# A change to a kernel

A Trainium2 kernel in raw Bass. Each change is traced through the code before it is run; then its result is given, and at the end why.

## The inputs

From the reference program:

~~~python
D_MODEL = 1024
BATCH = 1
SEQ = 512
DEPTH = 2
HEAD_DIM = 64
D_MIX = D_MODEL
DN_HEADS = 6
DN_WIDTH = DN_HEADS * HEAD_DIM
FX_HEADS = 6
FX_WIDTH = FX_HEADS * HEAD_DIM
POOL_GROUPS = 4
POOL_WIDTH = D_MIX - DN_WIDTH - FX_WIDTH
POOL_GROUP_DIM = POOL_WIDTH // POOL_GROUPS
POOL_WINDOWS = (2, 4, 8, 16)
CONV_WIDTH = 4
DN_CHUNK = 64
FX_BLOCK = 128
D_FF = 2816
N_EXPERTS = 8
TOP_K = 2
D_FF_EXPERT = 1536
N_DENSE = (DEPTH + 1) // 2
N_MOE = DEPTH // 2
EPS = 1e-6
N_IN = 4 * DN_WIDTH + 2 * DN_HEADS + 3 * FX_WIDTH + FX_HEADS + POOL_WIDTH
F32 = jnp.float32
DEPTH_2 = 1
CHUNK = 64
N_MEM = 256
A_HEADS = 8
A_HEAD_DIM = 64
A_WIDTH = A_HEADS * A_HEAD_DIM
DECAY_LORA = 64
AAA_LORA = 64
GATE_LORA = 128
LNX_EPS = 64e-5
B_BLOCKS = 8
B_WIDTH = 512
B_BLOCK_DIM = B_WIDTH // B_BLOCKS
B_CONV = 4
LRU_C = 8.0
X_HEADS = 4
X_HEAD_DIM = D_MODEL // X_HEADS
FFN_CONV = 3
NORM_EPS = 1e-6
RWKV_COLS = 3 * A_WIDTH + DECAY_LORA + AAA_LORA + GATE_LORA
_drawn_inputs = setup_inputs
def setup_inputs(seed=0):
    out = dict(first_inputs(seed))
    for name, value in second_inputs(seed + 1).items():
        if name != "x":
            out[name + "_2"] = value
    return out
def setup_inputs(seed=0):
    import zlib
    import numpy as np
    out = dict(_drawn_inputs(seed))
    spreads = {}
    factors = {'fx_qnorm': 3.849,
     'fx_knorm': 3.444,
     'b_in_2': 2.725,
     'k_k_2': 8.0,
     'k_a_2': 3.254,
     'lnx_g_2': 4.09,
     'lnx_b_2': 8.0,
     'conv_b_b_2': 3.892,
     'b_rg_a_2': 8.0,
     'b_rg_x_2': 8.0,
     'norm_x_g_2': 8.0,
     'norm_mem_g_2': 7.849,
     'ffn_conv_b_2': 33.618,
     'norm_ffn_g_2': 8.0}
    for name, (base, spread) in spreads.items():
        noise = np.random.default_rng([zlib.crc32(name.encode()), seed]).standard_normal(out[name].shape)
        drawn = base * np.exp(spread * noise) if base else spread * noise
        out[name] = __import__('jax').numpy.asarray(drawn.astype(out[name].dtype))
    for name, factor in factors.items():
        out[name] = (out[name] * factor).astype(out[name].dtype)
    return out
~~~

## The kernel

This version passes the check below. Parts that the changes do not touch are left out, as marked.

~~~python
import math
from contextlib import ExitStack
import concourse.bass as bass
from concourse import mybir
F32 = mybir.dt.float32
F32R = mybir.dt.float32r
ALU = mybir.AluOpType
ACT = mybir.ActivationFunctionType
AX = mybir.AxisListType
P = 128
T = 512
D = 1024
DT = D // P
TT = T // P
HD = 64
# ... lines 16 to 31 left out
def turn_identity(m, pe, out, n):
    for _ in range(n):
        pe.transpose(out, m.ident[:, :], m.ident[:, :])
# ... lines 35 to 38 left out
    def sb(self, name, shape, dt=F32):
        self.tensors += 1
        return self.enter_context(self.nc.sbuf_tensor(f"{self.what}_{self.tensors}_{name}", shape, dt))
    def banks(self):
        return self.m.all_banks
    def sem(self, name):
        s = self.m.free_sems.pop() if self.m.free_sems else self.nc.alloc_semaphore(f"{name}_{self.what}_{len(self.sems)}")
        self.sems.append(s)
        return s
# ... lines 48 to 55 left out
class Part:
    def __init__(self, sync=None, gpsimd=None, tensor=None, scalar=None, vector=None, start=None, first_tap=None, taps=None,
                 squares=None, sums=None, root=None, scaled=None, steps=None, opened=None):
        self.sync, self.gpsimd, self.tensor, self.scalar, self.vector = sync, gpsimd, tensor, scalar, vector
        self.start, self.first_tap, self.taps, self.squares, self.sums = start, first_tap, taps, squares, sums
        self.root, self.scaled, self.steps, self.opened = root, scaled, steps, opened
# ... lines 62 to 93 left out
    total = sum(len(names) * n for names, _, n, _, _ in params)
    stages = -(-total // P)
    m.early = Early(m, EARLY_AT)
    m.ident = persist.sb("ident", [P, P])
    m.ones = persist.sb("ones", [P, P])
# ... lines 99 to 111 left out
        ps = ph.banks()
        zeroed, filled, const, masked = ph.sem("zeroed"), ph.sem("filled"), ph.sem("const"), ph.sem("masked")
        x_landed = [ph.sem(f"x_landed{t}") for t in range(TT)]
        turned, copied_even, copied_odd = ph.sem("turned"), ph.sem("copied_even"), ph.sem("copied_odd")
# ... lines 116 to 182 left out
    def __init__(self, m, ph, ps, x, gain, hi, lo, n=T, full=None, rstd=None, keep=None):
# ... lines 184 to 255 left out
        self.tiles, self.hi, self.lo = tiles, hi, lo
# ... lines 257 to 293 left out
        self.rooted, self.scaled, self.rounded, self.done = (ph.sem(f"z_{n}") for n in ("rooted", "scaled", "rounded", "done"))
# ... lines 295 to 297 left out
        act.activation(self.logs, self.logs, ACT.Exp, scale=-0.5).then_inc(self.rooted, 1)
# ... lines 299 to 336 left out
        self.after, self.tiles_a_group = after, tiles_a_group
# ... lines 338 to 347 left out
        tiles = self.half(q)
# ... lines 349 to 355 left out
    pairs = groups // 2
# ... lines 357 to 376 left out
        ps = ph.banks()
        landed = [[ph.sem(f"landed{s}{q}") for q in range(2)] for s in range(2)]
        first = first and first(ph, ps[:, 7:8])
        rounded, split, full, taken = (ph.sem(s) for s in ("rounded", "split", "full", "taken"))
# ... lines 381 to 401 left out
        def place(j, i, k):
            job = jobs[j]
            slot = (group0[j] + k) % 2
            return slot, i * 2 + (group0[j] + k), [
                i * (16 * job.loads[q]) + (land0[j][slot][q] + 16 * job.loads[q] * (k // 2 + 1)) for q in range(2)]
        def bank(j, k):
            return 4 * ((group0[j] + k) % 2)
# ... lines 409 to 450 left out
        def walk(eng, split_group, empty, before, then, at_first, after_second, extra, opened=None):
# ... lines 452 to 683 left out
    scaled, silu_done, h_done, h_rounded = (ph.sem(n) for n in ("scaled", "silu_done", "h_done", "h_rounded"))
# ... lines 685 to 713 left out
    gate, up, down = m.ins["ffn_gate"][0], m.ins["ffn_up"][0], m.ins["ffn_down"][0]
    half = 11
# ... lines 716 to 725 left out
    m.before = persist.sb("before", [P, CH])
# ... lines 727 to 736 left out
    for base, step, mult in ((0, 1, -HD), (HD - 1, -1, HD)):
# ... lines 738 to 745 left out
    def step(ins):
        nonlocal n
        n += 1
        ins.then_inc(done, 1)
        pool.wait_ge(done, n)
    def keep(view, base, pattern, mult, op=ALU.is_ge, fill=0.0):
        step(pool.affine_select(out=view, in_=view, compare_op=op, fill=fill, base=base, pattern=pattern,
                                channel_multiplier=mult))
# ... lines 754 to 756 left out
        for half in halves:
# ... lines 758 to 760 left out
    for half in halves:
# ... lines 762 to 768 left out
        for half in halves:
# ... lines 770 to 778 left out
    H, pairs = r.heads, r.heads // 2
# ... lines 780 to 784 left out
        ps = ph.banks()
# ... lines 786 to 973 left out
    pairs = r.heads // 2
# ... lines 975 to 978 left out
        ps = ph.banks()
# ... lines 980 to 1098 left out
def turn_part(m, ph, ps, pairs, n=T, banks=8):
    nt = n // P
    tiles = [(src, dst, tile) for src, dst, k in pairs for tile in range(k)]
    turned, kept = ph.sem("turned"), ph.sem("kept")
# ... lines 1103 to 1109 left out
    def vector(dve):
        for k, (_, dst, tile) in enumerate(tiles):
            dve.wait_ge(turned, k + 1)
            dve.tensor_copy(dst[:, :, tile * P:(tile + 1) * P],
                            ps[:, k % banks, 0:n].rearrange("p (t n) -> p t n", t=nt)).then_inc(kept, 1)
    return Part(tensor=tensor, vector=vector)
def turn_phase(m, pairs, n=T):
# ... lines 1117 to 1134 left out
    return Job(groups, nf, load, hi if hi is not None else m.act_hi, lo if lo is not None else m.act_lo, dve, n=more.get("n", T))
def add_job(m, w, ps, nf=2):
# ... lines 1137 to 1156 left out
        ps = ph.banks()
# ... lines 1158 to 1160 left out
        rounded, split, full, taken = (ph.sem(s) for s in ("rounded", "split", "full", "taken"))
# ... lines 1162 to 1167 left out
        N = len(halves)
        bank = lambda g: 4 * (g % 2)
        early_landed = m.early.sent
        landed_by, total = [], [0, 0, 0]
# ... lines 1172 to 1301 left out
    sq_q, sq_k, spare = three(s["a_flat"][:, :]), three(s["z_flat"][:, :]), three(s["bd_flat"][:, :])
# ... lines 1303 to 1308 left out
    row = [ph.sb(f"row{q}", [P, T]) for q in range(2)]
# ... lines 1310 to 1314 left out
    (tap, conv, silu, squared, summed, logged, rooted, normed) = (
        ph.sem(n) for n in ("tap", "conv", "silu", "squared", "summed", "logged", "rooted", "normed"))
    (fsquared, fsummed, flogged, frooted, fnormed) = (
        ph.sem(n) for n in ("fsquared", "fsummed", "flogged", "frooted", "fnormed"))
    g_act, g_dve, rows_done, spread, made, turned, kept = (
        ph.sem(n) for n in ("g_act", "g_dve", "rows_done", "spread", "made", "turned", "kept"))
# ... lines 1321 to 1323 left out
    consts, landed, pooled, p_full, p_kept = (ph.sem(n) for n in ("consts", "landed", "pooled", "p_full", "p_kept"))
# ... lines 1325 to 1377 left out
    def keep(act, n, dst, p, bank=7):
# ... lines 1379 to 1499 left out
    steps = [0]
    def step(dve, ins):
        steps[0] += 1
        ins.then_inc(pooled, 1)
        dve.wait_ge(pooled, steps[0])
    def means(dve, j):
        src, into, other = xp[:, j], spare[:, 0], spare[:, 1]
# ... lines 1507 to 1514 left out
        for rows, total in ((slice(0, HD), into), (slice(HD, P), src)):
# ... lines 1516 to 1594 left out
    def turn(pe, src, p, bank=7):
# ... lines 1596 to 1664 left out
    return Part(sync=sync, gpsimd=gpsimd, scalar=scalar, vector=vector, tensor=tensor, start=start)
def forget_attention_part(m, ph, ps, r, fx, masked):
    H, PIECES = 6, 6 * TT
    q, k, v, v_tok, o_t, q_even, k_even = fx.q, fx.k, fx.v, fx.v_tok, fx.o, fx.q_even, fx.k_even
    prob, prob_t = (m.nc.alloc_sbuf_tensor_at(m.name(n), [P, DT, T], F32, offset=at) for n, at in (("prob", m.hi_at), ("prob_t", m.lo_at)))
    top, total = ph.sb("top", [P, 2, TT]), ph.sb("total", [P, 2, TT])
    v_turned, v_kept, even_copied, even_own, odd_own, odd_keys = (
        ph.sem(s) for s in ("v_turned", "v_kept", "even_copied", "even_own", "odd_own", "odd_keys"))
    scored, causal, topped, exped, inverse, normed, turned, kept, out_full, out_kept = (
        ph.sem(s) for s in ("scored", "causal", "topped", "exped", "inverse", "normed", "turned", "kept", "out_full", "out_kept"))
# ... lines 1675 to 1752 left out
    def scalar(act, n):
        if n == -2:
            copy_even(act, 0)
        if n == -1:
            for p in range(3):
# ... lines 1758 to 1763 stand in the diff
            if h >= 2:
                act.wait_ge(turned, TT * (h - 1))
                act.wait_ge(normed, TT * (h - 1))
            w = (i + 1) * P
            act.activation(prob[:, TT * (h % 2) + i, 0:w], ps[:, 4 + n % 2, 0:w], ACT.Exp, bias=top[:, h % 2, i:i + 1],
                           accum_out=total[:, h % 2, i:i + 1]).then_inc(exped, 1)
# ... lines 1770 to 1778 left out
                copy_even(act, p)
# ... lines 1780 to 1791 stand in the diff
            last = ps[:, 4 + n % 2, i * P:(i + 1) * P]
            dve.tensor_tensor(last, last, m.causal[:, :], ALU.add).then_inc(causal, 1)
            dve.wait_ge(causal, n + 1)
            if n >= 2 * TT:
                dve.wait_ge(exped, n - 2 * TT + 1)
            dve.tensor_reduce(top[:, h % 2, i:i + 1], ps[:, 4 + n % 2, 0:(i + 1) * P], AX.X, ALU.max, negate=True).then_inc(topped, 1)
        if n > LAG + 2 and (n - LAG - 2) % (2 * TT) == 0:
            pair = (n - LAG - 2) // (2 * TT) - 1
            dve.wait_ge(out_full, pair + 1)
            dve.tensor_copy(o_t[:, pair, :], ps[:, 7, :]).then_inc(out_kept, 1)
    part = Part(gpsimd=gpsimd, tensor=tensor, scalar=scalar, vector=vector)
    part.STEPS = PIECES + LAG + 3
    part.exped, part.kept, part.out_kept, part.PIECES, part.PAIRS = exped, kept, out_kept, PIECES, H // 2
    return part
def dn_core_phase(m, layer, r, fx, ready, then):
    nc = m.nc
    pairs, L = 3, 6
    with Phase(m, "core") as ph:
# ... lines 1810 to 1812 left out
        own = lambda p, k: (x, xt)[k][0:HD, p].rearrange("p k t n -> p (k t n)")
        ps = ph.banks()
# ... lines 1815 to 1817 left out
        low, exped = ph.sem("low"), ph.sem("exped")
# ... lines 1819 to 1823 left out
        weighed, squared, summed, logged, rounded, split = (
# ... lines 1825 to 1869 left out
        def _(pe):
# ... lines 1871 to 1963 left out
            for c in range(NCH):
                t, o = c // 2, (c % 2) * CH
                if c == 0:
# ... lines 1967 to 1974 stand in the diff
                if c == NCH - 1:
                    break
                attention.tensor(pe, SCAN + 2 * c)
# ... lines 1978 to 1985 stand in the diff
                attention.tensor(pe, SCAN + 2 * c + 1)
# ... lines 1987 to 2180 left out
            r.last = s.sb("last", [P, 3, NCH])
# ... lines 2182 to 2211 left out
EXPERTS = 8
QUAD = P // 4
SLOTS = P + QUAD
ITEMS = (2 * T + EXPERTS * (SLOTS - 1)) // SLOTS
ITEM_COLS = 16
PICKED = 2 * P
ROUTE_AT = 181_248
class Route:
    EARLY = 6
    GAIN = "norm2_1"
    def __init__(self, m):
# ... lines 2223 to 2225 left out
        self.squared, self.added, self.weighted = (m.nc.alloc_semaphore(f"route_{n}") for n in ("squared", "added", "weighted"))
# ... lines 2227 to 2243 left out
        def vector(dve, j, group):
            if group >= 1:
                dve.wait_ge(job.taken, job.base + group)
                for k in (2 * group - 2, 2 * group - 1):
                    self.weigh(dve, k)
# ... lines 2249 to 2251 left out
        return Part(tensor=lambda pe, j, group, f: None, scalar=scalar, vector=vector, gpsimd=gpsimd)
def route_phase(m, route, x_tok, x_rows, place, lists, table, slots, spare, piece):
    nc = m.nc
    E, N = EXPERTS, ITEM_COLS
    assert ITEMS <= N
    with Phase(m, "route") as ph:
# ... lines 2258 to 2264 stand in the diff
        ints, more_ints = ph.sb("ints", [P, P], mybir.dt.int32), ph.sb("more_ints", [P, 4, QUAD], mybir.dt.int32)
        rows_i, first_i = ph.sb("rows_i", [P, N], mybir.dt.int32), ph.sb("first_i", [P, 1], mybir.dt.int32)
        own_i = ph.sb("own_i", [P, TT, N], mybir.dt.int32)
# ... lines 2268 to 2273 stand in the diff
        mine, shift, before = (ph.sb(n, [P, N]) for n in ("mine", "shift", "before"))
# ... lines 2275 to 2290 stand in the diff
        def _(pool):
            pool.iota(ints[:, :], [[1, P]], base=1, channel_multiplier=0).then_inc(consts, 1)
            pool.iota(more_ints[:, :, :], [[0, 4], [1, QUAD]], base=P + 1, channel_multiplier=0).then_inc(consts, 1)
            pool.iota(rows_i[:, :], [[1, N]], base=0, channel_multiplier=0).then_inc(consts, 1)
            pool.iota(first_i[:, :], [[0, 1]], base=0, channel_multiplier=1).then_inc(consts, 1)
            pool.iota(own_i[:, :, :], [[P, TT], [0, N]], base=0, channel_multiplier=1).then_inc(consts, 1)
# ... lines 2297 to 2305 left out
        def _(sp):
            for t in range(TT):
                sp.wait_ge(kept, 2 * t + 2)
                sp.dma_start(x_rows[t * P:(t + 1) * P, :], x_tok[:, t, :]).then_inc(stored, 16)
            sp.wait_ge(stored, 16 * TT)
        @block.scalar
# ... lines 2312 to 2320 stand in the diff
                    t, half = pieces[n]
                    act.wait_ge(turned, n + 1)
# ... lines 2323 to 2329 stand in the diff
            act.activation(chosen_t[0:E, :], ps[0:E, 7, :], ACT.Copy).then_inc(chosen_kept, 1)
            act.wait_ge(t_full, 3)
            act.wait_ge(filled, 5)
            act.activation(tall[PROB, :], ps[0:E, 1, :], ACT.Copy).then_inc(prob_kept, 1)
# ... lines 2334 to 2338 left out
        def _(pe):
            def turn(n):
# ... lines 2341 to 2343 left out
                for k in range(4):
                    last = pe.transpose(ps[:, 2 + n % RING, k * P:(k + 1) * P], h[:, 4 * half + k, t * P:(t + 1) * P], m.ident[:, :])
                last.then_inc(turned, 1)
            pe.wait_ge(m.early.landed, w_landed)
# ... lines 2348 to 2366 stand in the diff
                    last = pe.transpose(ps[0:E, b, t * P:(t + 1) * P], src[:, t, :], m.ident[:, :])
                last.then_inc(t_full, 1)
            pe.wait_ge(chosen_kept, 1)
            pe.matmul(ps[0:E, 7, :], m.upto[0:E, 0:E], chosen_t[0:E, :], start=True, stop=True).then_inc(nth_full, 1)
            pe.wait_ge(v_done, STEPS["tiles"])
# ... lines 2372 to 2377 stand in the diff
            for t in range(TT):
                last = pe.matmul(ps[:, 1, t * 3 * N:(t + 1) * 3 * N], tall[0:DEEP, t * P:(t + 1) * P],
                                 wide[0:DEEP, :, :].rearrange("p a n -> p (a n)"), start=True, stop=True)
            last.then_inc(made, 1)
            pe.matmul(ps[0:1, 7, 0:N], expert[0:E, :], wide[0:E, 0, :], start=True, stop=True)
            pe.matmul(ps[0:1, 7, N:N + 1], m.ones[0:E, 0:1], tiles[0:E, :], start=True, stop=True).then_inc(made, 1)
        @block.vector
        def _(dve):
            n = 0
            def step(ins):
                nonlocal n
                n += 1
                ins.then_inc(v_done, 1)
                dve.wait_ge(v_done, n)
            for k in LATE:
# ... lines 2393 to 2427 stand in the diff
            step(dve.tensor_reduce(chosen[:, :, :], above[:, :, :, :], AX.X, ALU.add))
            step(dve.tensor_scalar(chosen[:, :, :], chosen[:, :, :], 2.0, None, ALU.is_lt))
            dve.wait_ge(exped, 1)
            step(dve.tensor_tensor(prob[:, :, :], prob[:, :, :], chosen[:, :, :], ALU.mult))
            step(dve.tensor_reduce(top[:, :], prob[:, :, :], AX.X, ALU.add))
# ... lines 2433 to 2438 stand in the diff
            step(dve.tensor_reduce(tiles[0:E, :], more[0:E, :], AX.X, ALU.add))
# ... lines 2440 to 2445 stand in the diff
            step(dve.tensor_scalar(mine[0:E, :], item[0:E, :], end[0:E, :], None, ALU.is_lt))
            step(dve.tensor_scalar(before[0:E, :], item[0:E, :], begin[0:E, :], None, ALU.is_ge))
            for q, rows in enumerate((RUN, PROB, NTH)):
                step(dve.tensor_tensor(wide[rows, q, :], mine[0:E, :], before[0:E, :], ALU.mult))
# ... lines 2450 to 2460 left out
def experts_phase(m, x_rows, y_rows, place, lists, table, slots, spare, piece, then):
    nc = m.nc
    PAIRS = 3
    A, B = 2 * PAIRS, 4
# ... lines 2465 to 2469 left out
        for half in group:
# ... lines 2471 to 2478 left out
    gate, up = (i_[n].rearrange("o e (k p) f -> p (o e) k f", p=P) for n in ("moe_gate", "moe_up"))
# ... lines 2480 to 2482 left out
    with Phase(m, "experts") as ph:
# ... lines 2484 to 2500 left out
        ps = ph.banks()
# ... lines 2502 to 2520 left out
        def _(sp):
            def load(i, v, e):
                c = v % U
                for q in range(2):
# ... lines 2525 to 2531 left out
                    else:
                        half, part = down_units[c - A]
# ... lines 2534 to 2723 left out
        def _(pe):
# ... lines 2725 to 2731 left out
            def turn_rows(n):
# ... lines 2733 to 2737 left out
                for d in range(DT):
                    last = pe.transpose(ps[:, 3, d * QUAD:(d + 1) * QUAD], xg_o[:, d * P:(d + 1) * P], m.ident[0:QUAD, 0:QUAD])
                last.then_inc(xg_turned, 1)
            pe.nop().then_inc(used, 2)
# ... lines 2742 to 2750 stand in the diff
                    pe.wait_ge(h_done, i * PAIRS + (j + 2))
                    pe.wait_ge(ht_done, i * PAIRS + (j + 1))
# ... lines 2753 to 2757 left out
                def rest_of_slots(v, x, first, begin, end):
                    kt = DT if v < A else 6
                    bank = 4 + (v % 2 if v < A else down_units[v - A][0])
# ... lines 2761 to 2768 left out
                def place_in(v):
                    if v < A:
                        return 0, True, True
                    part = down_units[v - A][1]
                    return 6 * part, part == 0, part == 1
                for v in range(U):
# ... lines 2775 to 2782 left out
                    else:
                        half, part = down_units[v - A]
# ... lines 2785 to 2827 left out
def moe_phase(m, route, then):
    x_rows = m.nc.dram_tensor("x_rows", [T, D], F32).ap()
    y_rows = m.nc.dram_tensor("y_rows", [3 * T, D], F32).ap()
    with Phase(m, "moe") as s:
        place, lists = s.sb("place", [P, TT, ITEM_COLS]), s.sb("lists", [P, TT, ITEM_COLS, 3])
        table, slots = s.sb("table", [1, ITEM_COLS + 1], mybir.dt.int32), s.sb("slots", [P, PICKED])
        spare, piece = s.sb("spare", [P, 2]), s.sb("piece", [P, 2])
# ... lines 2835 to 2838 left out
class SideTiles:
    def __init__(self, m, gain, rstd, weights, rows, at):
        place = lambda name, shape, offset: m.nc.alloc_sbuf_tensor_at(m.name(name), shape, F32, offset=offset)
# ... lines 2842 to 2847 left out
        self.landed, self.stored = ([m.nc.alloc_semaphore(f"{n}{q}") for q in range(2)] for n in ("side_landed", "side_stored"))
        self.weighted, self.full, self.kept, self.scaled = (
            m.nc.alloc_semaphore(n) for n in ("side_weighted", "side_full", "side_kept", "side_scaled"))
# ... lines 2851 to 2860 left out
    def tensor(self, pe, ps, n, steps=range(DT)):
# ... lines 2862 to 2879 left out
def rg_part(m, ph, ps, px, py, hi, lo, rg_w, gx, mult, lora_kept):
    i = m.ins
    N = 4
    wa, wx = rg_w
    xb, ga = (ph.sb(n, [P, N, T]) for n in ("xb", "ga"))
    lam, neg = ph.sb("lam", [P, N]), ph.sb("neg", [P, N])
    gelu, out, landed, conv, lam_a, lam_v, full, sig, v_done, a_done = (
        ph.sem(s) for s in ("gelu", "out", "landed", "conv", "lam_a", "lam_v", "full", "sig", "v_done", "a_done"))
# ... lines 2888 to 2891 left out
    bank = lambda n: n % 6
    def tensor(pe, n):
# ... lines 2894 to 2897 left out
        if n < 6:
            pe.wait_ge(lora_kept, n + 7)
# ... lines 2900 to 2908 stand in the diff
        act.wait_ge(lam_a, 1)
        act.activation(lam[:, :], lam[:, :], ACT.Exp, scale=-1.0).then_inc(lam_a, 1)
        act.wait_ge(lam_a, 2)
        act.activation(lam[:, :], lam[:, :], ACT.Ln, bias=m.ones[:, 0:1]).then_inc(lam_a, 1)
# ... lines 2913 to 2941 left out
    def start(dve):
        for j in range(N):
            dve.tensor_scalar(xb[:, j, :], px[:, j, :], col(m, "conv_b_w_3", j), col(m, "conv_b_b", j), ALU.mult,
                              ALU.add).then_inc(conv, 1)
            for s in range(1, 4):
# ... lines 2947 to 2952 stand in the diff
        dve.tensor_tensor(neg[:, :], lam[:, :], neg[:, :], ALU.subtract).then_inc(lam_v, 1)
# ... lines 2954 to 2961 left out
    def vector(dve):
        n = 1
        def step(ins):
            nonlocal n
            n += 1
            ins.then_inc(v_done, 1)
            dve.wait_ge(v_done, n)
        dve.wait_ge(v_done, 1)
        dve.wait_ge(a_done, 2 * N + 3)
        step(dve.tensor_tensor(mult[:, :, :], mult[:, :, :], px[:, :, :], ALU.mult))
        step(dve.memset(mult[:, :, 0:1], 1.0))
        step(dve.tensor_tensor(xb[:, :, :], xb[:, :, :], mult[:, :, :], ALU.mult))
        dve.wait_ge(gelu, 1)
        for j in range(N):
            step(dve.tensor_tensor_scan(px[:, j, :], ga[:, j, :], xb[:, j, :], 0.0, ALU.mult, ALU.add))
            step(dve.tensor_tensor(xb[:, j, :], px[:, j, :], py[:, j, :], ALU.mult))
        for j in range(N):
# ... lines 2979 to 2985 stand in the diff
    d = m.nc.alloc_sbuf_tensor_at(m.name("shift_d"), [P, 4, T], F32, offset=at)
# ... lines 2987 to 2989 left out
    def vector(dve, j, g):
        if (j, g) not in hooks:
            return
        n = hooks.index((j, g))
        tiles = parts[n]
        first, count = tiles[-1], len(tiles)
        if n == 0:
            dve.wait_ge(job.biased, N)
        else:
            dve.wait_ge(mixed, sum(len(t) for t in parts[:n]))
        x = rw[:, first:first + count]
        dve.tensor_tensor(d[:, 0:count, 1:T], x[:, :, 0:T - 1], x[:, :, 1:T], ALU.subtract).then_inc(diff, 1)
        dve.tensor_scalar(d[:, 0:count, 0:1], x[:, :, 0:1], -1.0, None, ALU.mult).then_inc(diff, 1)
        dve.wait_ge(diff, 2 * n + 2)
        for tile in tiles:
            dve.scalar_tensor_tensor(out=rw[:, tile, :], in0=d[:, tile - first, :], scalar=col(m, "mu_shift", tile), in1=rw[:, tile, :],
                                     op0=ALU.mult, op1=ALU.add).then_inc(mixed, 1)
# ... lines 3007 to 3011 left out
    return Part(tensor=lambda pe, j, g, f: None, scalar=scalar, vector=vector, gpsimd=lambda pool: None)
def rg_and_keys_phase(m, px, py, hi, lo, rw, side, lora, ld, a, g, rg_w, gx, mult, kk, b, bonus):
    with Phase(m, "rg") as ph:
        ps = ph.banks()
# ... lines 3016 to 3022 stand in the diff
            rg.sync(sp)
# ... lines 3024 to 3050 left out
        def _(act):
            up.scalar(act)
            rg.scalar(act, lambda act, n: side.keep(act, ps, n), keys)
            decays.scalar(act)
            side.keep(act, ps, 6)
# ... lines 3056 to 3063 stand in the diff
            keys.products(dve)
            rg.vector(dve)
            keys.bonus(dve)
class LoraWeights:
    def __init__(self, m, at):
# ... lines 3069 to 3071 left out
        self.landed = m.nc.alloc_semaphore("lora_landed")
    def load(self, sp):
        i = self.m.ins
        sp.dma_start(self.wa[0:HD, :], i["w_lora_up_2"][0]).then_inc(self.landed, 16)
        sp.dma_start(self.wa[HD:P, :], i["a_lora_up_2"][0]).then_inc(self.landed, 16)
# ... lines 3077 to 3087 stand in the diff
            lhs, rhs = ((wa[0:HD, cols], rw[0:HD, 12, :]), (wa[HD:P, cols], rw[HD:P, 12, :]), (wg[:, cols], rw[:, 13, :]))[q]
# ... lines 3089 to 3123 stand in the diff
    def __init__(self, m, ph, ps, rw, a, kk, b, bonus_rows):
        self.m, self.r, self.k, self.a, self.kk, self.b, self.rows = m, rw[:, 0:4], rw[:, 4:8], a, kk, b, bonus_rows
        self.one_less = ph.sb("one_less", [P, 4])
        self.sums = ps[:, self.BANK0:self.BANK0 + 4, :]
        self.done, self.rooted, self.summed = (ph.sem(n) for n in ("keys_done", "keys_rooted", "keys_summed"))
# ... lines 3129 to 3132 left out
    def step(self, dve, ins):
        self.n += 1
        ins.then_inc(self.done, 1)
        dve.wait_ge(self.done, self.n)
# ... lines 3137 to 3167 left out
        self.step(dve, dve.scalar_tensor_tensor(out=kk[:, :, :], in0=kk[:, :, :], scalar=-2.0 ** 15, in1=self.rows[:, :, :],
                                                op0=ALU.mult, op1=ALU.mult))
        self.step(dve, dve.scalar_tensor_tensor(out=self.b[:, :, :], in0=kk[:, :, :], scalar=-1.0, in1=self.a[:, :, :],
                                                op0=ALU.mult, op1=ALU.mult))
# ... lines 3172 to 3183 left out
def rw_scale_part(m, ph, rw, run, e, kk, b, bd, kd, last):
    N = 4
    r, k = rw[:, 0:4], rw[:, 4:8]
    v_done = ph.sem("v_done")
    chunks = lambda x: x.rearrange("p j (c t) -> p j c t", t=CH)
    def vector(dve):
        n = 0
        def step(ins):
            nonlocal n
            n += 1
            ins.then_inc(v_done, 1)
            dve.wait_ge(v_done, n)
        later = chunks(kk[:, :, :])[:, :, :, 1:CH].rearrange("p j c t -> p (j c) t")
        before = chunks(e[:, :, :])[:, :, :, 0:CH - 1].rearrange("p j c t -> p (j c) t")
        step(dve.tensor_tensor(later, later, before, ALU.mult))
        step(dve.tensor_copy(last[:, :, :], e[:, :, CH - 1:T:CH]))
        step(dve.tensor_tensor(b[:, :, :], b[:, :, :], run[:, :, :], ALU.mult))
        step(dve.tensor_tensor(k[:, :, :], k[:, :, :], run[:, :, :], ALU.mult))
        step(dve.tensor_tensor(r[:, :, :], r[:, :, :], e[:, :, :], ALU.mult))
        for j in range(N):
            end = last[:, j, :].unsqueeze(2).to_broadcast([P, NCH, CH])
            step(dve.tensor_tensor(chunks(bd[:, :, :])[:, j], chunks(b[:, :, :])[:, j], end, ALU.mult))
            step(dve.tensor_tensor(chunks(kd[:, :, :])[:, j], chunks(k[:, :, :])[:, j], end, ALU.mult))
    return Part(vector=vector, steps=v_done)
def rw_scale_and_turn_phase(m, rw, run, e, kk, b, bd, kd, v, r, side):
    N = 4
    with Phase(m, "rw_scale") as ph:
        ps = ph.banks()
        scale = rw_scale_part(m, ph, rw, run, e, kk, b, bd, kd, r.last)
        turned, kept = ph.sem("turned"), ph.sem("kept")
        block = ph.enter_context(m.nc.Block())
        tiles = [(v, r.v_tok, j, 0) for j in range(N)] + [(kk, r.a_tok, j, 1) for j in range(N)]
# ... lines 3216 to 3250 left out
ASIDE_BANKS = (2, 3, 6, 7)
# ... lines 3252 to 3325 left out
    def vector(dve, job, group):
        if (job, group) == (0, -1):
            for j in range(N):
                dve.wait_ge(summed, j + 1)
                dve.scalar_tensor_tensor(out=y[:, j, :], in0=bank(j), scalar=-1.0 / HD, in1=y[:, j, :], op0=ALU.mult,
                                         op1=ALU.add).then_inc(centred, 1)
        if (job, group) == (0, 1):
            for j in range(N):
                dve.wait_ge(rooted, j + 1)
                dve.scalar_tensor_tensor(out=y[:, j, :], in0=y[:, j, :], scalar=col(m, "lnx_g", j), in1=sq[:, j, :],
                                         op0=ALU.mult, op1=ALU.mult).then_inc(normed, 1)
            for j in range(N):
                dve.wait_ge(weighed, j + 1)
                dve.wait_ge(normed, j + 1)
                dve.scalar_tensor_tensor(out=y[:, j, :], in0=y[:, j, :], scalar=col(m, "lnx_b", j), in1=v[:, j, :],
                                         op0=ALU.add, op1=ALU.add).then_inc(shifted, 1)
            for j in range(N):
                dve.wait_ge(shifted, j + 1)
                dve.tensor_tensor(y[:, j, :], y[:, j, :], g[:, j, :], ALU.mult).then_inc(gated, 1)
        if (job, group) == (0, 2):
            for j in range(N):
                dve.wait_ge(rounded, j + 1)
                dve.tensor_tensor(lo[:, j, :], y[:, j, :], hi[:, j, :].bitcast(F32), ALU.subtract).then_inc(lo_done, 1)
        if (job, group) == (3, 2):
            for k in range(DT):
                dve.wait_ge(mem_rounded, 2 * (k // 2) + 2)
                dve.scalar_tensor_tensor(out=mem_lo[:, k, :], in0=mem_bank(k), scalar=col(m, "norm_mem_g", k),
                                         in1=mem_hi[:, k, :].bitcast(F32), op0=ALU.mult, op1=ALU.subtract).then_inc(mem_done, 1)
# ... lines 3354 to 3512 left out
def cross_attention_phase(m, q, k, v_tok, o_t, then):
    nc = m.nc
    H, M = 4, 256
# ... lines 3516 to 3621 left out
def cross_mixer(m, q, k, mem_hi, mem_lo, o_at):
    i = m.ins
    M = 256
# ... lines 3625 to 3640 left out
def conv_ffn_phase(m, last):
# ... lines 3642 to 3644 left out
    def all_jobs(ph, ps, norm):
        buffers, conv, wide, result = swiglu_buffers(ph, half), ph.sb("conv", [P, T]), ph.sb("wide", [P, T]), []
        for s in range(2):
# ... lines 3648 to 3660 left out
            def gate_of(eng, g, b, n, gated=gated, tap=tap, param=param):
                eng.tensor_tensor(wide[:, :], ps[:, b, :], norm.rstd[:, :], ALU.mult).then_inc(gated, 1)
                eng.wait_ge(tap[0], n)
                for d in (1, 2):
                    if d == 2:
                        eng.wait_ge(tap[1], n * 2 - 1)
                    ins = eng.scalar_tensor_tensor(out=conv[:, d:T], in0=wide[:, 0:T - d], scalar=param(f"ffn_conv_w_{2 - d}", g),
# ... lines 3668 to 3675 left out
class LastNorm:
    def __init__(self, m, gain):
# ... lines 3678 to 3680 left out
        self.squared, self.weighted, self.added = (m.nc.alloc_semaphore(f"last_{n}") for n in ("squared", "weighted", "added"))
# ... lines 3682 to 3790 left out
~~~

## The check

Each version is built for the chip and then run in the instruction-level simulator with its race detector on. The run must end, and the outputs must be finite and agree with the reference within bounds. A version can fail by a data race, a semaphore race, a deadlock, NaN or inf, wrong values, a read of memory that it has not written, or a refusal by the build. The simulator fills memory that was never written with NaN and refuses most reads of bytes that still belong to an earlier tile. The race detector takes semaphore waits and drains, with what follows from them, as order. Queue order serves between TensorE's matmuls and transposes, except in the row-tile case below; on another engine it does not order a compute instruction's write after an earlier compute instruction's read, whatever the distance. It also counts as data races, when nothing orders them, two engines on one PSUM bank and 32-partition quadrant, reads included; two matmuls from different row tiles of one tiling mode into one bank and quadrant; and two Pool instructions in which different Q7 cores both read or both write the same 16 partitions, the cores being counted from each operand's start partition. A wait on an engine's compute instruction covers its earlier compute instructions. Most reads of SBUF or PSUM bytes last written under another tensor's name are refused, padding included.

## Change 1, to the kernel above

~~~diff
--- before.py
+++ after.py
@@ -1758,6 +1758,11 @@
                 act.wait_ge(v_turned, p + 1)
                 act.activation(v_tok[:, :, p * P:(p + 1) * P], ps[:, 4 + p % 2, :].rearrange("p (t n) -> p t n", t=TT),
                                ACT.Copy).then_inc(v_kept, 1)
+        if 0 <= n - 1 < PIECES:
+            h, i = (n - 1) // TT, (n - 1) % TT
+            row = prob[:, TT * (h % 2) + i, 0:(i + 1) * P]
+            act.wait_ge(inverse, n)
+            act.activation(row, row, ACT.Copy, scale=total[:, h % 2, i:i + 1]).then_inc(normed, 1)
         if 0 <= n < PIECES:
             h, i = n // TT, n % TT
             act.wait_ge(topped, n + 1)
@@ -1780,12 +1785,8 @@
     def vector(dve, n):
         if 0 <= n - 1 < PIECES:
             h, i = (n - 1) // TT, (n - 1) % TT
-            w = (i + 1) * P
             dve.wait_ge(exped, n)
             dve.reciprocal(total[:, h % 2, i:i + 1], total[:, h % 2, i:i + 1]).then_inc(inverse, 1)
-            dve.wait_ge(inverse, n)
-            row = prob[:, TT * (h % 2) + i, 0:w]
-            dve.tensor_scalar(row, row, total[:, h % 2, i:i + 1], None, ALU.mult).then_inc(normed, 1)
         if 0 <= n < PIECES:
             h, i = n // TT, n % TT
             dve.wait_ge(scored, n + 1)
@@ -1967,8 +1968,8 @@
                     pe.wait_ge(w_kept, pairs)
                 if c:
                     pe.wait_ge(s_new, c + 1)
-                    for k in range(2):
-                        for p in range(pairs):
+                    for p in range(pairs):
+                        for k in range(2):
                             last = pe.matmul(ps[o:o + CH, k, p * HD:(p + 1) * HD], r.w_t[rows(k), p, c * CH:(c + 1) * CH],
                                              r.states[rows(k), c, p, :], start=True, stop=True)
                     last.then_inc(u_full, 1)
@@ -1978,8 +1979,8 @@
                 pe.wait_ge(u_new, c + 1)
                 if c == 0:
                     pe.wait_ge(tz_kept, pairs)
-                for k in range(2):
-                    for p in range(pairs):
+                for p in range(pairs):
+                    for k in range(2):
                         last = pe.matmul(ps[rows(k), 2 + c % 2, p * HD:(p + 1) * HD], r.bd_tok[o:o + CH, t, cols(p, k)],
                                          r.u_tok[o:o + CH, t, cols(p, k)], start=p == 0, stop=p == pairs - 1, skip_group_check=True)
                 last.then_inc(s_full, 1)
@@ -2258,7 +2259,7 @@
         h, acc = route.h, route.ring[:, 0, :]
         w = m.early.view(DT, E)
         w_landed = m.early.sent
-        root_tok, length_tok, no_root = ph.sb("root_tok", [P, TT]), ph.sb("length_tok", [P, TT]), ph.sb("no_root", [P, 1])
+        root_tok, length_tok, no_root = ph.sb("root_tok", [P, TT]), ph.sb("length_tok", [P, TT]), ph.sb("no_root", [P, 2])
         logits, prob, chosen = (ph.sb(n, [P, TT, E]) for n in ("logits", "prob", "chosen"))
         top = ph.sb("top", [P, TT])
         above, ties, lower = (ph.sb(n, [P, TT, E, E]) for n in ("above", "ties", "lower"))
@@ -2268,6 +2269,7 @@
         item, expert = ph.sb("item", [P, N]), ph.sb("expert", [P, 1])
         chosen_t, run = ph.sb("chosen_t", [P, T]), ph.sb("run", [P, T])
         tall, wide = ph.sb("tall", [P, T]), ph.sb("wide", [P, 3, N])
+        by_expert = ph.sb("by_expert", [P, P])
         LIMITS = -(-T // SLOTS)
         tiles, begin, end = (ph.sb(n, [P, 1]) for n in ("tiles", "begin", "end"))
         limits, more = (ph.sb(n, [P, LIMITS]) for n in ("limits", "more"))
@@ -2275,16 +2277,18 @@
         RUN, PROB, NTH, ONE = (slice(32 * q, 32 * q + E) for q in range(4))
         DEEP = 3 * 32 + E
         ps = ph.banks()
-        consts, filled, summed, root, logits_full, centred, exped, turned, kept, stored = (
-            ph.sem(n) for n in ("consts", "filled", "summed", "root", "logits_full", "centred", "exped", "turned", "kept", "stored"))
+        consts, filled, summed, root, full, by_expert_done, logits_full, centred, exped, turned, kept, stored = (
+            ph.sem(n) for n in ("consts", "filled", "summed", "root", "full", "by_expert_done", "logits_full", "centred", "exped", "turned",
+                                "kept", "stored"))
         v_done, t_full, chosen_kept, prob_kept, nth_full, nth_kept, ended, made = (
             ph.sem(n) for n in ("v_done", "t_full", "chosen_kept", "prob_kept", "nth_full", "nth_kept", "ended", "made"))
         block = ph.enter_context(nc.Block())
         pieces = [(t, half) for t in range(TT) for half in range(2)]
         RING = 5
+        TURNS = (16, 8)
         LATE = range(route.EARLY, DT)
         STEPS, n = {}, 0
-        for name, steps in (("root", 12 + 2), ("prob", 2 + 4 + 4), ("tiles", 3), ("wide", 10)):
+        for name, steps in (("logits", 4), ("root", 5), ("prob", 8), ("tiles", 9), ("wide", 13)):
             n += steps
             STEPS[name] = n
         @block.gpsimd
@@ -2312,9 +2316,10 @@
         def _(act):
             for k in LATE:
                 route.square(act, k)
-            act.activation(no_root[:, :], m.ones[:, 0:1], ACT.Sqrt)
+            act.activation(no_root[:, 0:1], m.ones[:, 0:1], ACT.Sqrt)
             act.wait_ge(summed, 1)
             act.activation(length_tok[:, :], ps[:, 0, 0:TT], ACT.Sqrt, scale=1.0 / D, bias=m.eps[:, 0:1]).then_inc(root, 1)
+            act.activation(no_root[:, 1:2], m.ones[:, 0:1], ACT.Exp)
             act.wait_ge(v_done, STEPS["root"])
             def keep(some):
                 for n in some:
@@ -2323,7 +2328,7 @@
                     act.activation(x_tok[:, t, half * BANK:(half + 1) * BANK], ps[:, 2 + n % RING, :], ACT.Copy,
                                    scale=root_tok[:, t:t + 1]).then_inc(kept, 1)
             keep(range(0, 1))
-            act.wait_ge(centred, 3)
+            act.wait_ge(centred, 1)
             act.activation(prob[:, :, :], prob[:, :, :], ACT.Exp).then_inc(exped, 1)
             keep(range(1, 4))
             act.wait_ge(t_full, 2)
@@ -2348,19 +2353,25 @@
             for k in range(DT):
                 pe.wait_ge(route.weighted, k + 1)
                 for t in range(TT):
-                    last = pe.matmul(ps[:, 7, t * E:(t + 1) * E], h[:, k, t * P:(t + 1) * P], w[:, k, :], start=k == 0 and t == 0,
-                                     stop=k == DT - 1 and t == TT - 1, skip_group_check=True)
-            last.then_inc(logits_full, 1)
+                    last = pe.matmul(ps[t * QUAD:t * QUAD + E, 7, 0:P], w[:, k, :], h[:, k, t * P:(t + 1) * P], start=k == 0,
+                                     stop=k == DT - 1, skip_group_check=True)
+            last.then_inc(full, 1)
             for n in range(2):
                 turn(n)
+            pe.wait_ge(by_expert_done, 1)
+            for t in range(TT):
+                of_tile = slice(t * QUAD, t * QUAD + E)
+                last = pe.transpose(ps[:, 4 + t, 0:E], by_expert[of_tile, :], m.ident[of_tile, of_tile])
+            last.then_inc(logits_full, 1)
             pe.wait_ge(route.added, DT - 1)
             for t in range(TT):
                 last = pe.matmul(ps[:, 0, t:t + 1], acc[:, t * P:(t + 1) * P], m.ones[:, 0:1], start=True, stop=True)
             last.then_inc(summed, 1)
+            pe.wait_ge(v_done, STEPS["logits"])
             for n in range(2, 5):
                 turn(n)
             pe.wait_ge(root, 1)
-            turn_identity(m, pe, ps[:, 1, 0:P], 6)
+            turn_identity(m, pe, ps[:, 1, 0:P], TURNS[0])
             pe.wait_ge(v_done, STEPS["prob"])
             for b, src in ((0, chosen), (7, chosen), (1, prob)):
                 for t in range(TT):
@@ -2372,6 +2383,7 @@
             pe.matmul(ps[0:E, 0, 0:1], m.upto[0:E, 0:E], tiles[0:E, :], start=True, stop=True).then_inc(ended, 1)
             for n in range(5, 8):
                 turn(n)
+            turn_identity(m, pe, ps[:, 2, 0:P], TURNS[1])
             pe.wait_ge(prob_kept, 1)
             pe.wait_ge(nth_kept, 1)
             pe.wait_ge(v_done, STEPS["wide"])
@@ -2393,35 +2405,26 @@
                 route.weigh(dve, k)
             for k in LATE:
                 route.add(dve, k)
+            dve.wait_ge(full, 1)
+            dve.tensor_copy(by_expert[:, :], ps[:, 7, 0:P]).then_inc(by_expert_done, 1)
             dve.wait_ge(consts, 5)
-            step(dve.tensor_copy(spare[:, 0:1], first_i[:, :]))
-            step(dve.tensor_scalar(spare[:, 1:2], spare[:, 0:1], float(P), None, ALU.add))
-            step(dve.tensor_scalar(piece[:, 0:1], spare[:, 0:1], float(QUAD), None, ALU.is_ge))
-            for q in (2, 3):
-                step(dve.scalar_tensor_tensor(out=piece[:, 0:1], in0=spare[:, 0:1], scalar=float(q * QUAD), in1=piece[:, 0:1],
-                                              op0=ALU.is_ge, op1=ALU.add))
-            step(dve.tensor_scalar(piece[:, 1:2], piece[:, 0:1], 4.0, None, ALU.add))
-            step(dve.tensor_copy(lists[:, :, :, 0], own_i[:, :, :]))
-            step(dve.tensor_copy(slots[:, 0:P], ints[:, :]))
-            step(dve.tensor_copy(slots[:, P:PICKED].rearrange("p (c n) -> p c n", c=4), more_ints[:, :, :]))
             step(dve.tensor_copy(item[:, :], rows_i[:, :]))
             step(dve.tensor_copy(expert[:, :], first_i[:, :]))
             step(dve.tensor_scalar(limits[:, :], item[:, 0:LIMITS], float(SLOTS), None, ALU.mult))
+            spread = lambda ap: ap.unsqueeze(2).to_broadcast([P, TT, E])
+            own = logits[:, :, :].unsqueeze(3).to_broadcast([P, TT, E, E])
+            other = logits[:, :, :].unsqueeze(2).to_broadcast([P, TT, E, E])
             dve.wait_ge(logits_full, 1)
-            step(dve.tensor_copy(logits[:, :, :], ps[:, 7, 0:TT * E].rearrange("p (t e) -> p t e", t=TT)))
+            step(dve.tensor_copy(logits[:, :, :], ps[:, 4:4 + TT, 0:E]))
+            assert n == STEPS["logits"]
+            step(dve.tensor_reduce(top[:, :], logits[:, :, :], AX.X, ALU.max))
+            step(dve.tensor_tensor(prob[:, :, :], logits[:, :, :], spread(top[:, :]), ALU.subtract))
+            step(dve.tensor_tensor(above[:, :, :, :], other, own, ALU.is_gt))
+            step(dve.tensor_tensor(ties[:, :, :, :], other, own, ALU.is_equal))
             dve.wait_ge(root, 1)
             step(dve.reciprocal(root_tok[:, :], length_tok[:, :]))
             assert n == STEPS["root"]
-            spread = lambda ap: ap.unsqueeze(2).to_broadcast([P, TT, E])
-            dve.tensor_reduce(top[:, :], logits[:, :, :], AX.X, ALU.max).then_inc(centred, 1)
-            dve.wait_ge(centred, 1)
-            dve.tensor_tensor(prob[:, :, :], logits[:, :, :], spread(top[:, :]), ALU.subtract).then_inc(centred, 1)
-            dve.wait_ge(centred, 2)
             dve.tensor_tensor(prob[:, :, :], prob[:, :, :], spread(root_tok[:, :]), ALU.mult).then_inc(centred, 1)
-            own = logits[:, :, :].unsqueeze(3).to_broadcast([P, TT, E, E])
-            other = logits[:, :, :].unsqueeze(2).to_broadcast([P, TT, E, E])
-            step(dve.tensor_tensor(above[:, :, :, :], other, own, ALU.is_gt))
-            step(dve.tensor_tensor(ties[:, :, :, :], other, own, ALU.is_equal))
             dve.wait_ge(filled, 5)
             step(dve.tensor_tensor(ties[:, :, :, :], ties[:, :, :, :], lower[:, :, :, :], ALU.mult))
             step(dve.tensor_tensor(above[:, :, :, :], above[:, :, :, :], ties[:, :, :, :], ALU.add))
@@ -2433,6 +2436,13 @@
             step(dve.reciprocal(top[:, :], top[:, :]))
             step(dve.tensor_tensor(prob[:, :, :], prob[:, :, :], spread(top[:, :]), ALU.mult))
             assert n == STEPS["prob"]
+            step(dve.tensor_copy(spare[:, 0:1], first_i[:, :]))
+            step(dve.tensor_scalar(spare[:, 1:2], spare[:, 0:1], float(P), None, ALU.add))
+            step(dve.tensor_scalar(piece[:, 0:1], spare[:, 0:1], float(QUAD), None, ALU.is_ge))
+            for q in (2, 3):
+                step(dve.scalar_tensor_tensor(out=piece[:, 0:1], in0=spare[:, 0:1], scalar=float(q * QUAD), in1=piece[:, 0:1],
+                                              op0=ALU.is_ge, op1=ALU.add))
+            step(dve.tensor_scalar(piece[:, 1:2], piece[:, 0:1], 4.0, None, ALU.add))
             dve.wait_ge(t_full, 1)
             step(dve.tensor_tensor_scan(run[0:E, :], m.ones[0:E, 0:1].to_broadcast([E, T]), ps[0:E, 0, :], 0.0, ALU.mult, ALU.add))
             step(dve.tensor_scalar(more[0:E, :], limits[0:E, :], run[0:E, T - 1:T], None, ALU.is_lt))
@@ -2440,6 +2450,9 @@
             assert n == STEPS["tiles"]
             dve.wait_ge(chosen_kept, 1)
             step(dve.tensor_tensor(tall[RUN, :], run[0:E, :], chosen_t[0:E, :], ALU.mult))
+            step(dve.tensor_copy(lists[:, :, :, 0], own_i[:, :, :]))
+            step(dve.tensor_copy(slots[:, 0:P], ints[:, :]))
+            step(dve.tensor_copy(slots[:, P:PICKED].rearrange("p (c n) -> p c n", c=4), more_ints[:, :, :]))
             dve.wait_ge(ended, 1)
             step(dve.tensor_copy(end[0:E, :], ps[0:E, 0, 0:1]))
             step(dve.tensor_tensor(begin[0:E, :], end[0:E, :], tiles[0:E, :], ALU.subtract))
@@ -2742,9 +2755,9 @@
             pe.nop().then_inc(raw_used, HALVES)
             pe.nop().then_inc(h_turned, 1)
             pe.nop().then_inc(silu_done, 1)
-            turn_identity(m, pe, ps[:, 7, 0:P], 10)
+            turn_identity(m, pe, ps[:, 7, 0:P], 6)
             list_slots(0)
-            turn_identity(m, pe, ps[:, 7, 0:P], 52)
+            turn_identity(m, pe, ps[:, 7, 0:P], 56)
             turn_rows(0)
             with pe.Fori(0, items(pe)) as i:
                 def turn(j):
@@ -2900,9 +2913,8 @@
         else:
             pe.wait_ge(sig, n - 5)
         w = wx if n >= N else wa
-        pe.matmul(ps[0:HD, bank(n), :], w[0:HD, j, :], xb[0:HD, j, :], start=True, stop=True).then_inc(full, 1)
-        pe.wait_ge(full, 2 * n + 1)
-        pe.matmul(ps[HD:P, bank(n), :], w[HD:P, j, :], xb[HD:P, j, :], start=True, stop=True).then_inc(full, 1)
+        for half in (slice(0, HD), slice(HD, P)):
+            pe.matmul(ps[half, bank(n), :], w[half, j, :], xb[half, j, :], start=True, stop=True).then_inc(full, 1)
     def scalar(act, keep, keys):
         act.activation(py[:, :, :], py[:, :, :], ACT.Gelu_apprx_tanh).then_inc(gelu, 1)
         act.activation(lam[:, :], lam_cols, ACT.Abs).then_inc(lam_a, 1)
@@ -2947,6 +2959,7 @@
                 dve.wait_ge(conv, 4 * j + s)
                 dve.scalar_tensor_tensor(out=xb[:, j, s:T], in0=px[:, j, 0:T - s], scalar=col(m, f"conv_b_w_{3 - s}", j),
                                          in1=xb[:, j, s:T], op0=ALU.mult, op1=ALU.add).then_inc(conv, 1)
+    def lambdas(dve):
         dve.tensor_scalar(neg[:, :], lam_cols, 0.0, None, ALU.min).then_inc(lam_v, 1)
         dve.wait_ge(lam_v, 1)
         dve.wait_ge(lam_a, 3)
@@ -2979,7 +2992,7 @@
             dve.wait_ge(out, j + 1)
             step(dve.tensor_tensor(lo[:, j, :], xb[:, j, :], hi[:, j, :].bitcast(F32), ALU.subtract))
     part = Part(sync=sync, tensor=tensor, scalar=scalar, start=start, vector=vector, scaled=gated, steps=sig)
-    part.v_done = v_done
+    part.v_done, part.lambdas = v_done, lambdas
     return part
 def shift_beside(m, ph, rw, job, at):
     N = 14
@@ -3016,7 +3029,7 @@
         up = lora_part(m, ph, ps, rw, ld, a, g, lora)
         rg = rg_part(m, ph, ps, px, py, hi, lo, rg_w, gx, mult, up.steps)
         keys = KeysPart(m, ph, ps, rw, a, kk, b, bonus)
-        decays = decays_part(m, ph, ld, gx, mult, up.scaled, rg.v_done)
+        decays = decays_part(m, ph, ld, gx, mult, up.steps, rg.v_done)
         block = ph.enter_context(m.nc.Block())
         @block.sync
         def _(sp):
@@ -3056,8 +3069,8 @@
         @block.vector
         def _(dve):
             rg.start(dve)
-            up.vector(dve)
             keys.squares(dve, up.steps)
+            rg.lambdas(dve)
             keys.lengths(dve)
             rg.scaled(dve)
             decays.vector(dve)
@@ -3077,11 +3090,13 @@
         sp.dma_start(self.wg[:, :], i["g_lora_up_2"][0]).then_inc(self.landed, 16)
 def lora_part(m, ph, ps, rw, ld, a, g, lora):
     wa, wg = lora.wa, lora.wg
-    full, kept, scaled = (ph.sem(s) for s in ("lora_full", "lora_kept", "lora_scaled"))
+    full, kept = (ph.sem(s) for s in ("lora_full", "lora_kept"))
+    def place(n):
+        return (n % 2, n // 2) if n < 8 else (2, n - 8)
     def tensor(pe):
         pe.wait_ge(lora.landed, 48)
         for n in range(12):
-            q, j = n // 4, n % 4
+            q, j = place(n)
             cols = slice(j * P, (j + 1) * P)
             if n >= 6:
                 pe.wait_ge(kept, n - 5)
@@ -3089,35 +3104,29 @@
             pe.matmul(ps[:, n % 6, :], lhs, rhs, start=True, stop=True).then_inc(full, 1)
     def scalar(act):
         for n in range(12):
-            q, j = n // 4, n % 4
+            q, j = place(n)
             act.wait_ge(full, n + 1)
             if q == 2:
                 act.activation(g[:, j, :], ps[:, n % 6, :], ACT.Copy).then_inc(kept, 1)
             else:
                 dst, name = ((ld, "w0"), (a, "a0"))[q]
                 act.activation(dst[:, j, :], ps[:, n % 6, :], ACT.Sigmoid, bias=col(m, name, j)).then_inc(kept, 1)
-    def vector(dve):
-        for j in range(4):
-            dve.wait_ge(kept, j + 1)
-            dve.tensor_scalar(ld[:, j, :], ld[:, j, :], -math.exp(-0.5), None, ALU.mult).then_inc(scaled, 1)
-    part = Part(tensor=tensor, scalar=scalar, vector=vector, steps=kept)
-    part.scaled = scaled
-    return part
-def decays_part(m, ph, ld, run, e, ld_scaled, rg_steps):
-    N = 4
+    return Part(tensor=tensor, scalar=scalar, steps=kept)
+def decays_part(m, ph, ld, run, e, lora_kept, rg_steps):
+    N, RATE = 4, math.exp(-0.5)
     GATED, MULT_READ = 1, 4
     scanned, raised = ph.sem("decays_scanned"), ph.sem("decays_raised")
     def vector(dve):
-        dve.wait_ge(ld_scaled, N)
+        dve.wait_ge(lora_kept, 8)
         dve.wait_ge(rg_steps, GATED)
         for j in range(N):
             dve.tensor_tensor_scan(run[:, j, :], m.reset[:, :], ld[:, j, :], 0.0, ALU.mult, ALU.add).then_inc(scanned, 1)
     def scalar(act):
         act.wait_ge(scanned, N)
         act.wait_ge(rg_steps, MULT_READ)
-        act.activation(e[:, :, :], run[:, :, :], ACT.Exp).then_inc(raised, 1)
+        act.activation(e[:, :, :], run[:, :, :], ACT.Exp, scale=-RATE).then_inc(raised, 1)
         act.wait_ge(raised, 1)
-        act.activation(run[:, :, :], run[:, :, :], ACT.Exp, scale=-1.0).then_inc(raised, 1)
+        act.activation(run[:, :, :], run[:, :, :], ACT.Exp, scale=RATE).then_inc(raised, 1)
     return Part(scalar=scalar, vector=vector)
 class KeysPart:
     BANK0 = 2
~~~

### Trace

1. Hunks in order.
 - Attention `scalar`/`vector`: row normalisation moves from DVE to ACT; `prob`, `total`, `inverse`, `normed`.
 - `dn_core` PE: two loop pairs swapped (`p` outer); banks k and 2 + c % 2.
 - `route_phase` declarations: `no_root` [P, 2], new `by_expert` [P, P], semaphores `full` and `by_expert_done`, `TURNS`, new `STEPS`.
 - Route ACT: Exp preload into `no_root[:, 1:2]`, `centred` threshold 3 becomes 1.
 - Route PE: logits computed expert-major in bank 7, transposed into banks 4..7, a wait on `STEPS["logits"]`, 16 identity turns in bank 1, 8 new ones in bank 2.
 - Route DVE: steps reordered, `by_expert` copy added.
 - Experts PE: identity counts 10/52 become 6/56, bank 7.
 - `rg_part`: the wait between half matmuls goes; `lambdas` split from `start`.
 - Lora/decays: order of the 12 tiles, the -exp(-0.5) factor moved into the two Exp scales, `scaled` removed.

2. Attention. For n = 1, ACT waits `act.wait_ge(inverse, n)`, value 1. DVE's reciprocal gives it after `exped` >= 1, which ACT's step 0 gave. Can ACT and DVE wait on each other? At step n ACT needs reciprocal n-1, which DVE issues at the head of its step n, before it needs `scored`; no cycle in these lines. At n = 8 (h = 2) the Exp overwrites `prob` rows and `total` of h = 0 after `normed` >= 4 and `turned` >= 4, so the `total` slot has been read. The last row needs a call with n = 24 = PIECES, and STEPS exceeds that; its call is left out. The row was written by ACT and is read by ACT through `inverse`, which follows `exped`, so the read is ordered.

3. `dn_core`. First loop: k = 0 and k = 1 are different row tiles, and write banks 0 and 1. Does swapping put two row tiles in one bank? The bank index is k, so each row tile keeps its own. Second loop: both k read rows o:o+CH, one row tile, and write partition halves rows(k) of one bank; `start=p == 0` still comes first in each half. The last instruction is still k = 1, p = 2. Closed.

4. Step counts on route DVE. logits: item, expert, limits, logits copy = 4. root: top, prob, above, ties, reciprocal = 5, so n = 9. prob: ties, above, chosen twice, prob, top, top, prob = 8, so 17. tiles: six spare/piece steps plus scan, more, tiles = 9, so 26. wide: the old 10 plus lists and two slots = 13, so 39. The asserts agree.

5. Expert-major logits. Output `ps[t * QUAD:t * QUAD + E, 7, 0:P]` starts at partitions 0, 32, 64, 96, with stationary `w[:, k, :]` of 8 columns. The Trainium skill's PSUM page states that `first_mm` clears bits per bank and written quadrant, so four open groups in four quadrants do not clear each other. DVE then copies all 128 partitions of bank 7, columns 0..127, after `full`. Partitions 8..31 of each quadrant are not written here; the tensor is the shared `m.all_banks`, so older bytes there carry the same name, though their writers are in left-out lines. Only rows of `of_tile` are used afterwards.

6. Transposes back. Row tile t reads partitions 32t..32t+7 and writes `ps[:, 4 + t, 0:E]`, banks 4, 5, 6, 7. Could two row tiles share a bank? No: one bank each. Bank 7 at t = 3 is rewritten after `by_expert_done`, which follows DVE's read. DVE reads banks 4..7 after `logits_full`. `turn(2..4)` write banks 4, 5, 6 after `v_done` >= 4, the end of that copy. Closed by `pe.wait_ge(v_done, STEPS["logits"])`.

7. Softmax ordering. `prob` is subtracted in a step, then scaled with `centred` 1 after the reciprocal step; ACT waits `centred` 1. `root_tok` is read by ACT after `v_done` >= 9. The moved lists, slots, spare and piece writes still follow `consts` >= 5. `no_root` column 1 exists. Nothing fails.

8. Identity turns in bank 1: 16 writes before the transposes of `prob` into bank 1. In the printed lines no reader of bank 1 precedes those; DVE and ACT read it only after `t_full`. Closed.

9. The new line `turn_identity(m, pe, ps[:, 2, 0:P], TURNS[1])`, after `for n in range(5, 8): turn(n)`. `turn` writes `ps[:, 2 + n % RING, ...]`, with RING = 5:
 - n = 0..4: banks 2, 3, 4, 5, 6
 - n = 5: bank 2; n = 6: bank 3; n = 7: bank 4.
 So bank 2 holds piece 5, that is `pieces[5]` = (2, 1), the second half of x tile 2, when the identity turns begin. Its reader is ACT's `keep`: `act.wait_ge(turned, n + 1)`, value 6, then `activation(x_tok[...], ps[:, 2 + n % RING, :], ACT.Copy, ...)`, incrementing `kept` to 6.

10. Is any wait between turn(5) and the identities enough to have `kept` at 6? The lines between are turn(6) and turn(7). Three lines at the head of `turn` are left out; ring reuse of banks 3 and 4 needs pieces 1 and 2 kept, `kept` >= 2 and >= 3, neither of which reaches 6. The later waits `prob_kept` and `nth_kept` come after the identities and concern other copies. The call itself has no wait: `turn_identity` only loops `pe.transpose(out, ...)`. Hence PE writes bank 2, columns 0..127, all four quadrants, with nothing printed ordering it after ACT's read.

11. Could TensorE's in-order completion help? It orders turn(5) before the identities, PE against PE only. ACT needs `turned` 6 and can read while turn(6), turn(7) or the identities run, or after them. The PSUM page in the Trainium skill says a TensorE write and a ScalarE read on one bank and quadrant at once collide. Even without overlap, identity values could replace columns 0..127 of the piece, so `x_tok` would also be wrong.

12. Experts: bank 7 still, total 62 turns as before; only the split around `list_slots(0)` shifts.

13. `rg_part`: halves write partitions 0..63 and 64..127 of one bank, from row tiles 0 and 64. Do they share a quadrant? No, so the removed wait is not needed for that rule; `full` still counts two per n.

14. Lora: for n < 8, q = n % 2, j = n // 2, so `ld` and `a` are complete at `kept` 8, which decays waits for. Exp(-RATE * sum) equals the former Exp of the scaled sum, and the inverse uses +RATE. The waits inside `squares` are left out; one of 5 + j for a tile j would still be met, since tile j is kept at 2j + 2 <= 5 + j for j up to 3.

15. Weighing: the bank 2 identities against ACT's read of piece 5 is the one fault found, unordered on every schedule and independent of values. A race report should precede any value comparison. The residual doubt is the three left-out lines of `turn`, which would need an unusually strong wait to close it. The forecast is a data race.

Verdict before the run: it fails with a data race (chance of passing: 6 in 100).

### Result

The version failed with a data race.

~~~text
PsumBankConflict: PSUM bank conflict (core 0): Activation READ(psum) and the earlier PE WRITE(psum) both use PSUM bank 2, partitions 0-31, and nothing orders them: the earlier instruction is PE instruction #6058 and engine Activation is only synchronized with PE instructions through #6042.
Prior Instruction I-10565 :  PE Matmult out=[dt.float32@psum_set+1024:[[4096, 128], [1, 128]]] in=[dt.float32@keep_1_1_ident_set:[[128, 128], [1, 128]], dt.float32@keep_1_1_ident_set:[[128, 128], [1, 128]]] start_tensor_calc=True stop_tensor_calc=True is_transpose=True tile_size=(128, 128) tile_position=(0, 0) 
Current Instruction I-10428 : ACT Activation wait:S[root_proj_6_10]>=6 out=[dt.float32@moe2_21_1_x_tok_set+2560:[[4096, 128], [1, 512]]] in=[dt.float32@psum_set+1024:[[4096, 128], [1, 512]], 0, dt.float32@route_22_1_root_tok_set+2:[[4, 128], [1, 1]], 0] func=ActivationFunctionType.Copy  update:S[rounded_proj_6_11]++1
~~~

## Trying a fix

Steps 9 and 10 found this. PE #6058 is the eighth identity, #6042 the last transpose of `turn(5)`: four each for `turn(6)` and `turn(7)`, then eight. ACT's `>=6` is its `turned` wait. The turns need a bank already read; bank 5 qualifies through `chosen_kept`.

~~~diff
--- before.py
+++ after.py
@@ -2384,5 +2384,5 @@
             for n in range(5, 8):
                 turn(n)
-            turn_identity(m, pe, ps[:, 2, 0:P], TURNS[1])
+            turn_identity(m, pe, ps[:, 5, 0:P], TURNS[1])
             pe.wait_ge(prob_kept, 1)
             pe.wait_ge(nth_kept, 1)
~~~

Bank 5 last held piece 3, which ACT keeps in `keep(range(1, 4))`, before the copy that raises `chosen_kept`; PE has waited for that. Pieces 5 to 7 use banks 2, 3 and 4, so nothing live remains there. No wait is added, hence no new deadlock. The doubt lies in later parts of the change that the first report may hide, chiefly the removed `rg_part` wait and the reordered lora tiles. Chance of passing: 82 in 100.

The patched version passed the check.

The pass bears out the forecast. The patch cures the fault: the eight identities now write bank 5, whose reader the earlier `chosen_kept` wait covers. It adds no wait and gives up no part of the change; the turns stay before the `prob_kept` wait. The pass covers all hunks together, not each alone, and the patched version was not run on a chip.

## Why change 1 failed

The rule that decides the case is the check's: two engines on one PSUM bank and 32-partition quadrant need an order between them, a read included. The PSUM page of the Trainium skill gives the chip's side of it. Before the change, no printed line of this phase wrote bank 2 again after turn(5), so the copy out of it needed no later protection.

A chip could be harmed too, if the two meet in time or the identities land first: per that page, colliding reads return wrong data with an error, and an identity landing first would replace 128 columns of the piece. Not run.

The trace in hindsight. The forecast of a data race was right, and steps 9 to 11, which decided it, hold.

Step 10 rested on the left-out head of `turn`; the result settles that no wait there orders the identities after the copy. Step 4's total of 39 rests partly on left-out lines: only eight of the old ten steps, and no assert for "wide", are printed. Step 14's `squares` waits are also unseen. The patched version passes with the other hunks unchanged, which settles those doubts for the check.

To carry over. When a TensorE write is added into a PSUM bank, filler included, work out what the bank holds at that point in the quadrants written, and find the order, direct or through other waits, that puts the write after any read or write of them by another engine; TensorE's own order covers only the earlier TensorE write, the row-tile case apart.
